# A change to a kernel

A Trainium2 kernel in Tile. Each change is traced through the code before it is run; then its result is given, and at the end why.

## The inputs

From the reference program:

~~~python
D_MODEL = 1024
BATCH = 1
SEQ = 1024
DEPTH = 2
GRID_W = 64
CTX_LEN = 256
N_MOD = 6
EPS = 1e-6
MLA_HEADS = 8
MLA_NOPE = 64
MLA_ROPE = 32
MLA_V = 64
MLA_Q_LORA = 256
MLA_KV_LORA = 128
ROPE_BASE = 10000.0
Q_BLOCK = 128
CONV_CH = 256
CONV_K = 31
HY_CH = 256
HY_ORDER = 2
HY_SHORT_K = 3
HY_EMB = 33
HY_BANDS = 16
HY_HID = 64
HY_DECAY_SLOW = 3.07
HY_DECAY_FAST = 15.35
MLA_OUT = MLA_HEADS * MLA_V
MIX_WIDTH = MLA_OUT + CONV_CH + HY_CH
OFF_KV = MLA_Q_LORA
OFF_CONV = OFF_KV + MLA_KV_LORA + MLA_ROPE
OFF_HY = OFF_CONV + 2 * CONV_CH
IN_COLS = OFF_HY + (HY_ORDER + 1) * HY_CH
N_EXPERTS = 16
EXPERT_FF = 1024
CAPACITY_FACTOR = 2
kernel_name = 'hybrid_mla_conformer_hyena_ec_block'
~~~

The reference program's inputs, by name, type and shape:

~~~text
x: float32 [1, 1024, 1024]
c: float32 [1, 1024]
ctx: float32 [1, 256, 1024]
c_ctx: float32 [1024]
mod_w: float32 [2, 1024, 6144]
mod_b: float32 [2, 6144]
norm1_g: float32 [2, 1024]
w_in: float32 [2, 1024, 1696]
q_a_g: float32 [2, 256]
w_q_b: float32 [2, 256, 768]
kv_a_g: float32 [2, 128]
w_kv_b: float32 [2, 128, 1024]
conv_dw_w: float32 [2, 31, 256]
conv_dw_b: float32 [2, 256]
conv_ln_g: float32 [2, 256]
conv_ln_b: float32 [2, 256]
hy_short_w: float32 [2, 3, 768]
hy_short_b: float32 [2, 768]
hy_w1: float32 [2, 33, 64]
hy_b1: float32 [2, 64]
hy_w2: float32 [2, 64, 64]
hy_b2: float32 [2, 64]
hy_w3: float32 [2, 64, 1024]
hy_sin_freq: float32 [2, 2, 64]
hy_decay: float32 [2, 256]
hy_skip: float32 [2, 2, 256]
group_norm_g: float32 [2, 1024]
w_out: float32 [2, 1024, 1024]
norm2_g: float32 [2, 1024]
router_w: float32 [2, 1024, 16]
w_gate: float32 [2, 16, 1024, 1024]
w_up: float32 [2, 16, 1024, 1024]
w_down: float32 [2, 16, 1024, 1024]
final_norm_g: float32 [1024]
~~~

## The kernel

This version passes the check below. Parts that the changes do not touch are left out, as marked.

~~~python
import math
from contextlib import ExitStack
from itertools import chain
from types import SimpleNamespace
import numpy as np
import concourse.bass as bass
import concourse.tile as tile
from concourse import bacc as _bacc
from concourse import mybir
from concourse.bass_utils import run_bass_kernel_spmd as _run
from concourse.masks import make_identity
F32 = mybir.dt.float32
# ... lines 13 to 17 left out
AX = mybir.AxisListType
EPS = 1e-6
ATT_SCALE = 96.0 ** -0.5
NPT = 16
NPT_RAW = 3
SLACK, DEN = (4, 4), (2, 2)
# ... lines 24 to 27 left out
    before = iter(())
# ... lines 29 to 35 left out
        for _ in before:
            yield
        before = part
    for _ in before:
        yield
class Kernel:
    def __init__(self, nc, tc, A, out, es, dbg=None):
        self.nc, self.tc, self.A, self.out, self.dbg = nc, tc, A, out, dbg or {}
        self.T, self.S, self.V, self.G = nc.tensor, nc.scalar, nc.vector, nc.gpsimd
        self.pp = None
        self.dp = es.enter_context(tc.tile_pool(name="dram", bufs=1, space=bass.MemoryType.DRAM))
        self.cp = es.enter_context(tc.tile_pool(name="const", bufs=1))
# ... lines 48 to 50 left out
    def pool(self, es, name, bufs=2, side=None):
# ... lines 52 to 57 left out
        def ps(tag, shape=(128, 512)):
            self.n += 1
            return pool.tile(list(shape), F32, name=f"{tag}{self.n}", tag=tag, bufs=tags[tag])
        return ps
    def t(self, pool, shape, dt, tag, bufs=None):
        self.n += 1
        return pool.tile(list(shape), dt, name=f"{tag}_{self.n}", tag=tag, bufs=bufs)
# ... lines 65 to 67 left out
    def hilo(self, hi, lo, src, eng=None):
        self.S.activation(hi, src, AF.Copy)
        (eng or self.V).tensor_tensor(lo, src, hi.bitcast(F32), ALU.subtract)
    def mm3(self, out, ah, al, bh, bl, first, last):
        mm = self.T.matmul
        mm(out, ah, bh, start=first, stop=False, skip_group_check=True)
        mm(out, ah, bl, start=False, stop=False, skip_group_check=True)
        return mm(out, al, bh, start=False, stop=last, skip_group_check=True)
    def mm(self, out, a, b, first=True, last=True):
        return self.T.matmul(out, a, b, start=first, stop=last, skip_group_check=True)
# ... lines 78 to 82 left out
        nc, A, cp = self.nc, self.A, self.cp
        self.ident = self.t(cp, [128, 128], F32, "ident")
# ... lines 85 to 87 left out
        self.ones = self.t(cp, [128, 64], F32, "ones")
# ... lines 89 to 99 left out
        self.yd = [[self.t(d, [n, 128, 1280], F32, f"yd{l}{n}") for n in (3, 1, 4)] for l in range(2)]
        self.xd = [self.t(d, [1024, 1024], F32, f"xd{l}") for l in range(2)]
        self.xc = self.t(d, [256, 1024], F32, "xc")
        self.hd = [self.t(d, [1280 - 256 * l, 1024], F32, f"hd{l}") for l in range(2)]
    def mod(self, l, P, ps):
        nc, A, V = self.nc, self.A, self.V
# ... lines 106 to 134 left out
        V = self.V
# ... lines 136 to 147 left out
    def filter_mlp(self, F, P, PL, ps, taps):
        nc, A, S, V, G = self.nc, self.A, self.S, self.V, self.G
# ... lines 150 to 170 left out
        for k, w in enumerate((w1, w2)):
            K = 128 if k else 33
# ... lines 173 to 189 left out
        A, S, V, G = self.A, self.S, self.V, self.G
# ... lines 191 to 218 left out
        nc, A, S, V, G = self.nc, self.A, self.S, self.V, self.G
# ... lines 220 to 238 left out
        P = pools[-1]
# ... lines 240 to 297 left out
    def filters(self):
        A = self.A
        with ExitStack() as es:
            M = self.pool(es, "mod", 2)
            F = {"f": self.pool(es, "taps", 1), "p": self.pool(es, "sums", 1)}
            ps = self.banks(es, macc=2, p=6)
            steps = chain(self.mod(0, M, ps), self.mod(1, M, ps))
# ... lines 305 to 310 left out
            units = [("pe", 0, 0, 0, 0), ("pe", 0, 1, 0, 1), ("pe", 1, 2, 0, 2), ("pe", 1, 3, 0, 3), ("pe", 2, 8, 2, 0)]
# ... lines 312 to 341 left out
    def win(self, l, M):
        nc, A, S, V, G = self.nc, self.A, self.S, self.V, self.G
        last = l == 1
        right = {} if last else {"side": "right"}
        with ExitStack() as es:
            H = self.pool(es, f"hT{l}", 1, **right)
            hh = self.t(H, [128, 8, 1280], F32R, "hTh")
            hl = self.t(H, [128, 8, 1280], F32R, "hTl")
            with ExitStack() as es2:
                if last:
                    PA = self.pool(es2, f"qka{l}", 1)
                    P = self.pool(es2, f"qkv{l}", 2)
                    PX = self.pool(es2, f"qkx{l}", 1)
                else:
                    PX = self.pool(es2, f"qkx{l}", 1)
                    PA = self.pool(es2, f"qka{l}", 1)
# ... lines 358 to 363 left out
                wh = self.t(PA, [128, 8, 448], F32R, "wth", bufs=1)
                wl = self.t(PA, [128, 8, 448], F32R, "wtl", bufs=1)
                for k in range(0, 8, 2):
                    wr = self.t(PA, [128, 1024], F32, "xin", bufs=2)[:, :896].rearrange("p (k n) -> p k n", k=2)
# ... lines 368 to 373 left out
                for g0, g1 in ((0, 4), (4, 8), (8, 10)):
                    ctx = g0 == 8
                    N = 128 * (g1 - g0)
                    xs = []
                    for i in range(g0, g1):
# ... lines 379 to 385 left out
                        sr = self.t(self.cp, [128, 2], F32, "st", bufs=4)
# ... lines 387 to 392 left out
                    for k in range(8):
# ... lines 394 to 396 left out
                        sl = slice(128 * g0, 128 * g0 + N)
# ... lines 398 to 403 left out
                    tq = [None if noq and f < 2 else ps("q") for f in range(4)]
                    for i in range(g0, g1):
                        p = ps("mm")
# ... lines 407 to 413 left out
                        if not noq:
                            S.activation(jk, p[:, 0:256], AF.Square, scale=1.0 / 16, accum_out=st[:, 0:1])
                        S.activation(jk[:, 0:128], p[:, 256:384], AF.Square, scale=128.0 ** -0.5, accum_out=st[:, 1:2])
                        self.rsqrt(r[:, int(noq):2], st[:, int(noq):2])
                        if not noq:
                            S.activation(u[:, 0:256], p[:, 0:256], AF.Copy, scale=r[:, 0:1])
                        S.activation(u[:, 256:384], p[:, 256:384], AF.Copy, scale=r[:, 1:2])
# ... lines 421 to 427 left out
                        for f in range(4):
                            if tq[f] is None:
                                continue
                            w = 128 if f < 3 else 32
                            self.T.transpose(tq[f][0:w, 128 * j:128 * j + 128], u[:, 128 * f:128 * f + w], self.ident)
                    for f in range(3):
                        if tq[f] is None:
                            continue
# ... lines 436 to 448 stand in the diff
                with self.tc.issue_after(self.scaled.ins):
                    V.memset(pad, 0.0)
                chunks = [(0, 512), (512, 512)] + ([] if last else [(1024, 256)])
                th = None
                for m in range(10):
                    wr = self.t(P, [128, 8, 128], F32, "wfr")
                    nc.sync.dma_start(wr, A["w_fm"][l][m])
                    wh = self.t(P, [128, 8, 128], F32R, "wfh")
                    wl = self.t(P, [128, 8, 128], F32R, "wfl")
                    self.hilo(wh, wl, wr)
                    pss = []
                    for c, N in chunks:
                        p = ps("mm")
                        for k in range(8):
                            self.mm3(p[:, :N], wh[:, k, :], wl[:, k, :], hh[:, k, c:c + N], hl[:, k, c:c + N], k == 0, k == 7)
                        pss.append(p)
                    if m in (0, 2):
                        th = self.t(P, [128, 1280], F32, "th")
                        for (c, N), p in zip(chunks, pss):
                            S.activation(th[:, c:c + N], p[:, :N], AF.Tanh, scale=0.5)
# ... lines 469 to 491 left out
        S, V, G = self.S, self.V, self.G
# ... lines 493 to 505 left out
    def conv(self, l, M, P, ps):
        nc, S, V = self.nc, self.S, self.V
        acc, w2 = M["cacc"], M["cw2"]
        for i in range(10 if l == 0 else 8):
# ... lines 510 to 520 left out
            V.tensor_scalar(xh, p[:, 0:256], mv[:, 0:1], r, ALU.subtract, ALU.mult)
            pb = ps("hx", (128, 2, 128))
            zz = self.t(P, [128, 3, 256], F32, "gt", bufs=2)[:, 0:1].rearrange("p a (b c) -> p (a b) c", b=2)
            for ct in range(2):
                self.T.transpose(pb[:, ct, :], xh[:, 128 * ct:128 * ct + 128], self.ident)
            for ct in range(2):
                S.activation(zz[:, ct, :], pb[:, ct, :], AF.Identity, bias=w2[:, ct, 33:34], scale=w2[:, ct, 32:33])
# ... lines 528 to 530 left out
            nc.sync.dma_start(self.yd[l][2][0:2, :, 128 * i:128 * i + 128].rearrange("c p t -> p c t"), zz)
    def mla(self, l, M):
        nc, A, S, V, G = self.nc, self.A, self.S, self.V, self.G
        last = l == 1
        with ExitStack() as es:
            P = self.pool(es, f"mla{l}", 2, **({} if last else {"side": "right"}))
            H = self.pool(es, f"hy{l}", 1)
            ps = self.banks(es, s=2, o=1, p=3, hx=1, ha=1)
# ... lines 539 to 563 stand in the diff
                    p = ps("p")[:, :256]
                    s = slice(128 * k, 128 * k + 128)
                    self.mm3(p, M["kvh"][:, s], M["kvl"][:, s], wh, wl, True, True)
# ... lines 567 to 605 stand in the diff
                        taken += 1
                        next(chain, None)
                for i, u in enumerate(w):
                    if n + 1 < len(units):
# ... lines 610 to 626 stand in the diff
                if h == 0:
                    self.conv(l, M, H, ps)
                    for _ in self.hyena(l, M, H, ps):
# ... lines 630 to 712 stand in the diff
                        st.sums[i] = pt
                        continue
                    sm = st.sums[i] if n > 1 else self.t(P, [128, 512], F32, "psum", bufs=3)
                    (V if tail and n > 8 else G).tensor_tensor(sm[:, :N], st.sums[i][:, :N], pt[:, :N], ALU.add)
                    st.sums[i] = sm
                if kt == kts[-1]:
                    st.out = self.t(P, [128, 512], F32, "ao", bufs=2)
                    S.activation(st.out[:, :N], st.o[:, :N], AF.Copy)
            u.score, u.pv = score, pv
            return u
        def finish():
            den = ps("p")
            for i in range(2):
                self.mm(den[64 * i:64 * i + 64, :N], self.ones, st.sums[i][:, :N])
            rd = self.t(P, [128, 512], F32, "rd", bufs=1)
            S.activation(rd[:, :N], den[:, :N], AF.Copy)
# ... lines 729 to 745 stand in the diff
        n = 1024 if last else 1280
# ... lines 747 to 759 stand in the diff
            self.hilo(T[(slice(None), 0) + sl], T[(slice(None), 1) + sl], p)
        def product(px, gt, u, w, y):
            x = px.rearrange("p (s c) -> p s c", s=2)
            m1 = self.t(P, [128, 2, 256], F32, "m1y", bufs=1)[:, :, :w]
            m2 = self.t(P, [128, 2, 256], F32, "m2y", bufs=1)[:, :, :w]
            re = gt[:, 0:3:2, :] if u == 0 else gt[:, 0:1, :].to_broadcast([128, 2, w])
            V.tensor_tensor(m1, x, re, ALU.mult)
            V.tensor_tensor(m2, x[:, ::-1, :], gt[:, 1:2, :].to_broadcast([128, 2, w]), ALU.mult)
            G.tensor_tensor(m1[:, 0], m1[:, 0], m2[:, 0], ALU.add)
            G.tensor_tensor(m1[:, 1], m1[:, 1], m2[:, 1], ALU.subtract)
            self.hilo(y[0], y[1], m1)
        def operands():
            return tuple(self.t(P, [128, 2, 256], F32R, f"y{x}", bufs=2) for x in "hl")
        def load_g(u, gd, o, c=slice(0, 256)):
            w = 3 if u == 0 else 2
            g = self.t(P, [128, 3, 256], F32, "gt", bufs=2)[:, :, c]
            nc.sync.dma_start(g[:, 0:w, :], gd[u, o, :, 0:w, c])
            return g
        def halves(o, blk):
            fw, ci, si = ((("C2", "S2"), "C2i", "S2i"), (("C4", "C4"), "C4", "C4"))[blk]
            T = self.t(P, [128, 2, 2, 2, 256], F32R, "hT", bufs=2)
# ... lines 781 to 829 left out
        def whole(o, ct, D):
            T = self.t(P, [128, 2, 4, 2, 128], F32R, "hT", bufs=2)
# ... lines 832 to 838 left out
            for j in range(4):
                g = load_g(4 + j, self.gd[l], o, slice(128 * ct, 128 * ct + 128))
                p = ps("hx")[:, 0:256]
                c = slice(128 * j, 128 * j + 128)
                for b in range(4):
                    self.mm3(p, D[b][0][:, 0, c], D[b][1][:, 0, c], T[:, 0, b], T[:, 1, b], b == 0, b == 3)
                if j % 2 == 0:
                    y = operands()
                ys.append([x[:, :, 128 * (j % 2):128 * (j % 2) + 128] for x in y])
                product(p, g, 4 + j, 128, ys[j])
                yield 0
            e, q = EO[:, ct, 0], EO[:, ct, 1]
            for s in range(2):
                acc = ps("ha")
                for j, (yh, yl) in enumerate(ys):
                    self.mm3(acc, yh[:, s], yl[:, s], D[j][0][:, 0], D[j][1][:, 0], j == 0, j == 3)
                if s == 0:
                    V.tensor_tensor(q, q, acc, ALU.add)
                    yield 1
                else:
                    V.tensor_tensor(e, e, acc[:, ::-1], ALU.add)
            y = v[:, ct]
            V.tensor_tensor(y[:, 0:512], e, q, ALU.add)
# ... lines 862 to 868 stand in the diff
        def context(o):
            T = self.t(P, [128, 2, 2, 256], F32R, "hT", bufs=2)
            da, db = table(A["k_dctx"][:, :, 0:3]), table(A["k_dctx"][:, :, 3:6])
            dc = [tuple(x[:, m % 3] for x in (da, db)[m // 3]) for m in range(6)]
            for ct in range(2):
                s = v[:, ct, 1024:1280]
                V.tensor_tensor(cx[:, 0, ct], s[:, 0:128], s[:, 255:127:-1], ALU.add)
                V.tensor_tensor(cx[:, 1, ct], s[:, 0:128], s[:, 255:127:-1], ALU.subtract)
            p = ps("hx", (128, 2, 256))
            for i in range(2):
                for ct in range(2):
                    self.T.transpose(p[:, i, 128 * ct:128 * ct + 128], cx[:, i, ct], self.ident)
            split(T, p, ())
            yield 0
            y = []
            for u, cd, sd, dc_, ds_ in ((0, 0, 1, 0, 1), (1, 2, 3, 1, 0)):
                g = load_g(u, self.gdc, o)
                p = ps("hx")
                for s, m, i in ((0, cd, dc_), (1, sd, ds_)):
                    self.mm3(p[:, 256 * s:256 * s + 256], dc[m][0], dc[m][1], T[:, 0, i], T[:, 1, i], True, True)
                y.append(operands())
                product(p, g, u, 256, y[u])
                yield 0
            pq = ps("ha")
            for u, ic, is_ in ((0, 4, 5), (1, 2, 3)):
                yh, yl = y[u]
                for ct in range(2):
                    c = slice(128 * ct, 128 * ct + 128)
                    for s, m in ((0, ic), (1, is_)):
                        a = 256 * ct + 128 * (s if u == 0 else 1 - s)
# ... lines 899 to 905 stand in the diff
                S.activation(a, pq[:, 256 * ct + 128:256 * ct + 256], AF.Copy)
                b = pq[:, 256 * ct:256 * ct + 128]
                y = v[:, ct, 1024:1280]
                V.tensor_tensor(y[:, 0:128], b, a, ALU.add)
                V.tensor_tensor(y[:, 255:127:-1], b, a, ALU.subtract)
                V.tensor_tensor(y, y, x[:, ct], ALU.mult)
            yield 1
        def parts(o):
            for ct in range(2):
                V.tensor_tensor(fe[:, ct], v[:, ct, 511::-1], v[:, ct, 512:1024], ALU.add)
                V.tensor_tensor(v[:, ct, 0:512], v[:, ct, 0:512], v[:, ct, 1023:511:-1], ALU.subtract)
            for blk in range(2):
                yield halves(o, blk)
            D = [table(A["k_C45"][:, :, b:b + 1, :]) for b in range(4)]
            for ct in range(2):
                yield whole(o, ct, D)
            if not last:
                yield context(o)
        for o in range(2):
            yield from lap(parts(o))
        for ct in range(2):
            nc.sync.dma_start(self.yd[l][2][2 + ct][:, :n], v[:, ct, :n])
    def wout(self, l, R):
        nc, A, S, V, G = self.nc, self.A, self.S, self.V, self.G
        last = l == 1
        nt = 8 if last else 10
        W = 128 if last else 256
        with ExitStack() as es:
            PO = self.pool(es, f"woo{l}", 1)
            if last:
                P = self.pool(es, f"woy{l}", 2)
                PW = self.pool(es, f"wow{l}", 1)
                PX = self.pool(es, f"wox{l}", 2)
            else:
                PW = self.pool(es, f"wow{l}", 1)
                P = self.pool(es, f"woy{l}", 2)
                PX = self.pool(es, f"wox{l}", 2, side="right")
# ... lines 943 to 947 left out
            wh, wl = [None] * 8, [None] * 8
            def row():
                return self.t(PO, [128, 1024], F32, "xres", bufs=3)
            def weights(ks, pool):
                for k in ks:
                    wr = row()
                    nc.sync.dma_start(wr, A["w_o"][l][:, k, :])
                    wh[k], wl[k] = (self.t(pool, [128, 1024], F32R, f"wo{x}{k}", bufs=1) for x in "hl")
                    S.activation(wh[k], wr, AF.Copy, scale=gn[:, k:k + 1])
                    V.scalar_tensor_tensor(wl[k], wr, gn[:, k:k + 1], wh[k].bitcast(F32), ALU.mult, ALU.subtract)
            groups = ((0, 4, 512), (4, 6, 256), (6, 8, 256))
            Y, T = {}, {}
# ... lines 960 to 986 left out
            def product(y, g, c, d, bank="mm"):
                a, b, _ = groups[g]
                p = ps(bank)
                yh, yl, _ = y
# ... lines 991 to 1007 left out
            def heads(i):
                s = int(i >= 8)
                c = 128 * i % W
                t, y = T[i], Y[128 * i - c]
                r = scales(y[2], c, (0,))
                x = row()
                if l == 0:
                    src = A["x"][128 * i:128 * i + 128] if not s else A["ctx"][128 * (i - 8):128 * (i - 8) + 128]
                else:
                    src = self.stream(0, i)
                nc.sync.dma_start(x, src)
                for c2 in range(2):
                    d = slice(512 * c2, 512 * c2 + 512)
                    p = product(y, 0, c, d)
                    V.scalar_tensor_tensor(t[:, d], p, r, t[:, d], ALU.mult, ALU.add)
                    (G if s else V).tensor_tensor(t[:, d], t[:, d], rows[2, s][:, d], ALU.mult)
                    (G if s else V).tensor_tensor(x[:, d], t[:, d], x[:, d], ALU.add)
                nc.sync.dma_start(self.stream(l, i), x)
                h = self.t(PX, [128, 1024], F32, "h2")
                s1 = self.t(PX, [128, 1], F32, "s1")
                r1 = self.t(PX, [128, 1], F32, "r1")
                S.activation(h, x, AF.Square, scale=1.0 / 32, accum_out=s1)
                R["normed"] = self.rsqrt(r1, s1)
                hT = self.t(PX, [128, 8, 128], F32, "h2T")
                for b in range(2):
                    d = slice(512 * b, 512 * b + 512)
                    V.scalar_tensor_tensor(h[:, d], x[:, d], r1, rows[4, s][:, d], ALU.mult, ALU.mult)
                    V.tensor_tensor(h[:, d], h[:, d], rows[3, s][:, d], ALU.add)
                    p = ps("tp", (128, 4, 128))
                    for k in range(4):
                        self.T.transpose(p[:, k, :], h[:, 128 * (4 * b + k):128 * (4 * b + k) + 128], self.ident)
                    S.activation(hT[:, 4 * b:4 * b + 4, :], p, AF.Copy)
                nc.sync.dma_start(self.hd[l][128 * i:128 * i + 128], h)
                pl = ps("rt")
                for k in range(8):
                    j = k % 4
                    self.mm(pl[32 * j:32 * j + 32, 0:128], rw[:, k, :], hT[:, k, :], k < 4, k >= 4)
                lp = self.t(PX, [128, 128], F32, "lpart")
                V.tensor_copy(lp, pl[:, 0:128])
                pl2 = ps("rt")
                self.mm(pl2[:, 0:16], lp, sel16)
                V.tensor_copy(R["lg"][:, i, :], pl2[:, 0:16])
# ... lines 1050 to 1073 left out
            if not last:
                ar, wk = (self.t(PX, [16, 256], F32, n, bufs=1) for n in ("arc", "wkc"))
# ... lines 1076 to 1078 left out
    def affinities(self, R, s):
        S, V = self.S, self.V
# ... lines 1081 to 1083 left out
        mx = self.t(R["pool"], [128, n], F32, f"rmx{s}")
# ... lines 1085 to 1092 left out
        G = self.G
# ... lines 1094 to 1100 left out
        V = self.V
# ... lines 1102 to 1116 left out
        V.tensor_copy(R["slot"][:, 8:10, :].rearrange("p a b -> p (a b)"), p[:, :32])
        self.selected(R, 1)
    def route(self, R, ps, tag, P):
        V = self.V
        self.affinities(R, 0)
        flat = lambda x: x.rearrange("p a b -> p (a b)")
        ar, wk, so, mv, a, b, th = (P[:, 128 * j:128 * j + 128] for j in range(7))
# ... lines 1124 to 1172 left out
        V.tensor_copy(flat(R["slot"][:, 0:8, :]), p[:, 0:128])
        self.selected(R, 0)
    def moe(self, l, R):
        nc, A, S, V, G = self.nc, self.A, self.S, self.V, self.G
        last = l == 1
        with ExitStack() as es:
            PA = self.pool(es, f"moa{l}", 1)
            if last:
                PM = self.pool(es, f"mob{l}", 1)
# ... lines 1182 to 1185 left out
            else:
                PB = self.pool(es, f"raw{l}", 1)
                PM = P = self.pool(es, f"moe{l}", 2)
# ... lines 1189 to 1259 left out
            def weights(nm, e, kh, after=None):
                w = large()
                if after is not None:
                    V.tensor_copy(w[:, 0, 0:1], after)
                nc.sync.dma_start(w, A[nm][l, e].rearrange("(p k) n -> p k n", k=8)[:, 4 * kh:4 * kh + 4, :])
                return w
            def product(w, kh, x, accs, early=0):
                for kk in range(4):
                    wh = self.t(PM, [128, 1024], F32R, "mwh", bufs=4 if last else 6)
                    wl = self.t(PM, [128, 1024], F32R, "mwl", bufs=4 if last else 6)
# ... lines 1270 to 1295 left out
            def hidden(e):
# ... lines 1297 to 1303 left out
                hl = self.t(P, [128, 8, 128], F32R, *(("xl", 2) if last else ("hl2", 1)))
# ... lines 1305 to 1420 left out
    def run(self, stop=None):
# ... lines 1422 to 1426 left out
        self.nc.gpsimd.dma_start(self.iota, self.A["k_iota"])
        self.half = self.t(self.cp, [64, 1], F32, "half")
        self.nc.gpsimd.dma_start(self.half, self.A["k_half"])
        self.filters()
        for l in range(2):
# ... lines 1432 to 1438 stand in the diff
                     "qh": self.t(MP, [128, 2, 1280], F32R, "qh"), "ql": self.t(MP, [128, 2, 1280], F32R, "ql"),
                     "tab": self.t(MP, [128, 1024], F32, "tab")}
                self.win(l, M)
                if stop == f"win{l}":
                    return
# ... lines 1444 to 1446 left out
            with ExitStack() as es:
                RP = self.pool(es, f"rt{l}", 1)
                R = {"pool": RP, "lg": self.t(RP, [128, 10, 16], F32, "lg"), "aff": self.t(RP, [128, 10, 16], F32, "aff"),
                     "slot": self.t(RP, [128, 10, 16], F32, "slot"), "rhs": self.t(RP, [128, 10, 16, 4], F32R, "rhs")}
                for nm in ("same", "before"):
                    R[nm] = self.t(RP, [128, 128], F32, f"rows_{nm}")
                    self.nc.sync.dma_start(R[nm], self.A["k_" + nm])
                self.wout(l, R)
                if stop == f"wo{l}":
                    return
                self.moe(l, R)
# ... lines 1458 to 1466 left out
def _mat(a):
    t, f = a.shape
    return np.stack([p.reshape(t // 128, 128, f).transpose(1, 0, 2) for p in _parts(a)], axis=1).copy()
def _constants():
# ... lines 1471 to 1473 left out
    s16 = np.zeros((128, 16), np.float32)
# ... lines 1475 to 1478 left out
    k["k_iota"] = np.tile(ii(1, 129, dtype=np.float32), (128, 1))
    k["k_tid"] = ii(1280, dtype=np.float32).reshape(10, 128).T.copy()
    r, e = np.divmod(ii(128), 16)
    k["k_same"] = (e[:, None] == e).astype(np.float32)
    k["k_before"] = ((e[:, None] == e) & (r[:, None] < r)).astype(np.float32)
    k["k_half"] = np.repeat(ii(2, dtype=np.float32) - 2048, 32)[:, None].copy()
    row, col = np.repeat(ii(16, dtype=np.float32), 64), np.tile(ii(64, dtype=np.float32), 16)
    inv = np.float32(10000.0) ** (-ii(0, 16, 2, dtype=np.float32) / np.float32(16))
    ang = np.stack([row[:, None] * inv, col[:, None] * inv], axis=1).astype(np.float32)
# ... lines 1488 to 1497 stand in the diff
        f32 = np.float32
        t = np.linspace(0.0, 1.0, n, dtype=f32)
        w = (f32(2.0 * math.pi) * ii(n, dtype=f32) / f32(n)).astype(f32)
        f = np.linspace(1e-4, 15, 16, dtype=f32)
        fw = (w[:, None] * f[None, :]).astype(f32)
        z = np.concatenate([t[:, None], np.cos(fw), -np.sin(fw)], axis=-1).astype(f32)
        a = ii(n // 2)
        pos = np.concatenate([a, np.where(a == 0, n // 2, n - a)])
        zs.append(z[pos].T)
        ts.append(-t[pos].reshape(n // 128, 128).T)
    k["k_zT"] = np.concatenate(zs, axis=1).copy()
    k["k_tneg"] = np.concatenate(ts, axis=1).copy()
# ... lines 1510 to 1524 left out
        return np.stack([_mat(m) for m in outs])
# ... lines 1526 to 1539 left out
    def dct(h):
# ... lines 1541 to 1544 left out
        mm = np.where(m == 0, h, m)
# ... lines 1546 to 1555 left out
    k["k_dctx"] = np.concatenate([_mat(m) for m in (c2, s2, c4, s4, c2i, s2i)], axis=2).copy()
    return k
_SWAP = np.concatenate([np.concatenate([ii + 8 + np.arange(8), ii + np.arange(8)]) for ii in (0, 16)])
def arrays(**I):
    I = {k: np.ascontiguousarray(np.asarray(v)) for k, v in I.items()}
    L = 2
    a = {"x": I["x"].reshape(1024, 1024), "ctx": I["ctx"].reshape(256, 1024)}
    a["cc"] = np.stack([I["c"].reshape(128, 8), I["c_ctx"].reshape(128, 8)], axis=2).copy()
# ... lines 1564 to 1567 left out
    kr = 384
    tm = np.concatenate([w[:, :, 0:416], w[:, :, kr:kr + 32][:, :, _SWAP]], axis=2)
    a["w_tm"] = tm.reshape(L, 128, 8, 448).copy()
    fm = [672, 416, 800, 544] + [928 + 128 * j for j in range(6)]
# ... lines 1572 to 1581 stand in the diff
    a["conv_cols"] = cw.reshape(L, 2, 128, 35).transpose(0, 2, 1, 3).copy()
    hs = np.concatenate([I["hy_short_w"].transpose(0, 2, 1), I["hy_short_b"][..., None]], axis=2)
    a["hy_short"] = hs.reshape(L, 6, 128, 4).transpose(0, 2, 1, 3).copy()
    f = I["hy_sin_freq"]
    a["hy_cols"] = np.stack([I["hy_b1"], f[:, 0], I["hy_b2"], f[:, 1]], axis=2).copy()
    a["gn_cols"] = I["group_norm_g"].reshape(L, 8, 128).transpose(0, 2, 1).copy()
    a["w_o"] = I["w_out"].reshape(L, 8, 128, 1024).transpose(0, 2, 1, 3).copy()
    a["router_w"] = I["router_w"].reshape(L, 8, 128, 16).transpose(0, 2, 1, 3).copy()
# ... lines 1590 to 1594 left out
    A = {n: nc.dram_tensor(f"in_{n}_dram", v.shape, mybir.dt.from_np(v.dtype), kind="ExternalInput").ap()
         for n, v in a.items()}
# ... lines 1597 to 1601 left out
~~~

## The check

Each version is built for the chip and then run in the instruction-level simulator with its race detector on. The run must end, and the outputs must be finite and agree with the reference within bounds. A version can fail by a data race, a semaphore race, a deadlock, NaN or inf, wrong values, a read of memory that it has not written, or a refusal by the build. The simulator fills memory that was never written with NaN and refuses most reads of bytes that still belong to an earlier tile. Tile gives a tile its slot at its first write; tiles of one tag take their slots in the order in which the code first writes them, while other ready work may be reordered; a deadlock over slots is found when the kernel is built. The race detector takes semaphore waits and drains, with what follows from them, as order. Queue order serves between TensorE's matmuls and transposes, except in the row-tile case below; on another engine it does not order a compute instruction's write after an earlier compute instruction's read, whatever the distance. It also counts as data races, when nothing orders them, two engines on one PSUM bank and 32-partition quadrant, reads included; two matmuls from different row tiles of one tiling mode into one bank and quadrant; and two Pool instructions in which different Q7 cores both read or both write the same 16 partitions, the cores being counted from each operand's start partition. A wait on an engine's compute instruction covers its earlier compute instructions. Most reads of SBUF or PSUM bytes last written under another tensor's name are refused, padding included.

## Change 1, to the kernel above

~~~diff
--- before.py
+++ after.py
@@ -436,13 +436,17 @@
                         dh, dl = (M["qh"][:, f, sl], M["ql"][:, f, sl]) if f < 2 else (M["kvh"][:, sl], M["kvl"][:, sl])
                         S.activation(dh, tq[f][:, :N], AF.Copy, scale=gq[:, f:f + 1])
                         V.scalar_tensor_tensor(dl, tq[f][:, :N], gq[:, f:f + 1], dh.bitcast(F32), ALU.mult, ALU.subtract)
-                    S.activation(M["kr"][64:96, sl], tq[3][0:32, :N], AF.Copy)
-                    V.tensor_tensor(M["kr"][96:128, sl], tq[3][0:32, :N], M["kr"][64:96, sl].bitcast(F32), ALU.subtract)
+                    ks = M["ks"]
+                    S.activation(ks[0:32, sl], tq[3][0:32, :N], AF.Copy)
+                    S.activation(ks[64:96, sl], tq[3][0:32, :N], AF.Copy)
+                    V.tensor_tensor(ks[32:64, sl], tq[3][0:32, :N], ks[0:32, sl].bitcast(F32), ALU.subtract)
             with ExitStack() as es2:
                 P = self.pool(es2, f"wfm{l}", 2)
                 ps = self.banks(es2, mm=8)
                 nc.scalar.dma_start(M["tab"], A["k_tab"])
                 self.heads(l, 0, M)
+                G.memset(M["ks"][96:128, :].bitcast(F32), 0.0)
+                V.tensor_scalar(M["ks"][96:100, :], M["ks"][96:100, :].bitcast(F32), -1.0, None, ALU.add)
                 sc = self.t(P, [128, 6, 4], F32, "scols", bufs=1)
                 nc.sync.dma_start(sc, A["hy_short"][l])
                 pad = M["pad"]
@@ -539,25 +543,16 @@
             tab = M["tab"]
             def operand(nm, n):
                 return tuple(self.t(P, [128, n], F32R, f"{nm}{x}", bufs=1) for x in "hl")
-            Qs, Ks, Cs = [], [], []
-            for i in range(2):
-                Qs.append(operand(f"Q{i}", 1024))
-                Ks.append(operand(f"K{i}", 1280))
-                Cs.append(None if last else operand(f"QC{i}", 256))
-            def fixed(i):
-                K = Ks[i]
-                S.activation(K[0][64:96, :], M["kr"][64:96, :].bitcast(F32), AF.Copy)
-                S.activation(K[1][64:96, :], M["kr"][96:128, :].bitcast(F32), AF.Copy)
-                G.memset(K[0][96:128, :].bitcast(F32), 1.0)
-                G.memset(K[1][96:128, :].bitcast(F32), 0.0)
-                for Q in (Qs[i], Cs[i]):
-                    for x in Q or ():
-                        G.memset(x[96:128, :].bitcast(F32), 0.0)
+            Ks = [operand(f"K{i}", 1280) for i in range(2)]
+            Qs = [(operand(f"Q{i}", 512), operand(f"R{i}", 512)) for i in range(2)]
+            Cs = None if last else (operand("QC", 256), operand("RC", 256))
+            def fixed(Q):
+                for x in Q[1]:
+                    G.memset(x[96:128, :].bitcast(F32), 0.0)
             Vt = [None] * 10
-            self.turned = {}
             def values(i):
                 wr = self.t(P, [128, 512], F32, "rd", bufs=1)[:, :256]
-                wh, wl = (self.t(M["pool"], [128, 2, 128], F32R, f"wq{x}", bufs=1).rearrange("p a b -> p (a b)") for x in "hl")
+                wh, wl = (self.t(P, [128, 2, 256], F32R, f"wq{x}", bufs=1)[:, 0] for x in "hl")
                 nc.sync.dma_start(wr, A["w_v"][l][:, 256 * i:256 * i + 256])
                 self.hilo(wh, wl, wr)
                 for k in range(10):
@@ -567,39 +562,46 @@
                     v = Vt[k] = self.t(P, [128, 256], F32, f"Vt{k}", bufs=1)
                     S.activation(v, p, AF.Copy)
                     yield
-            def prepare(h):
-                K, Q, QC = Ks[h % 2], Qs[h % 2], Cs[h % 2]
-                if h == 0:
-                    fixed(0)
-                elif h == 1:
-                    with self.tc.issue_after(self.turned[0].ins):
-                        fixed(1)
-                yield from self.queries(P, ps, l, h, M, Q, QC, tab)
-                yield from self.keys(P, ps, l, h, M, K)
-                yield from self.largest(P, ps, K, Q, 1024, 0, 1280, h == 0)
-                if QC:
-                    yield from self.largest(P, ps, K, QC, 256, 1024, 256, h == 0)
+            def prepare(g, c):
+                K, Q = Ks[g % 2], Qs[c]
+                if g == 0:
+                    fixed(Q)
+                    if c and Cs:
+                        fixed(Cs)
+                first = g == c == 0
+                if c == 0:
+                    yield from self.weights(P, l, g, M)
+                yield from self.queries(P, ps, l, M, Q, 512 * c, 512, tab)
+                if first:
+                    self.turned = self.rotated
+                if c == 0:
+                    yield from self.keys(P, ps, l, M, K)
+                elif Cs:
+                    yield from self.queries(P, ps, l, M, Cs, 1024, 256, tab)
+                yield from self.largest(P, ps, M, K, Q, 512, 0, 1280, first)
+                if c and Cs:
+                    yield from self.largest(P, ps, M, K, Cs, 256, 1024, 256, False)
             windows = []
-            for h in range(8):
-                w = []
-                if h % 2 and not last:
-                    w += self.attend(P, ps, l, [(h - 1 + j, Ks[j], Cs[j], 0, 256, 1024) for j in range(2)], Vt, range(8, 10))
-                w += self.attend(P, ps, l, [(h, Ks[h % 2], Qs[h % 2], c, 512, c) for c in (0, 512)], Vt, range(10))
-                windows.append(w)
+            for g in range(4):
+                for c in range(2):
+                    w = []
+                    if c and not last:
+                        w += self.attend(P, ps, l, M, g, Ks[g % 2], Cs, 1024, 256, Vt, range(8, 10))
+                    windows.append(w + self.attend(P, ps, l, M, g, Ks[g % 2], Qs[c], 512 * c, 512, Vt, range(10)))
             units = [u for w in windows for u in w]
             vals = values(0)
-            for i, _ in enumerate(prepare(0)):
-                if i >= 6:
+            for i, _ in enumerate(prepare(0, 0)):
+                if i >= 7:
                     next(vals, None)
             for _ in vals:
                 pass
-            units[0].score(0)
-            units[0].score(1)
+            units[0].score()
             n, later = 0, []
             for h, w in enumerate(windows):
-                chain, steps = (prepare(h + 1), 33 if last else 38) if h < 7 else (iter(()), 0)
+                g, c = (h + 1) // 2, (h + 1) % 2
+                chain, steps = (prepare(g, c), (16 if last else 20) if c else 19) if h < 7 else (iter(()), 0)
                 vals, valued = values(1) if h == 3 else None, 0
-                taken, slots = 0, 3 * len(w) - SLACK[l]
+                taken, slots = 0, 2 * len(w) - SLACK[l]
                 def slot(j):
                     nonlocal taken
                     while taken < steps * (j + 1) / slots:
@@ -610,17 +612,15 @@
                         if i == len(w) - 1:
                             for _ in chain:
                                 pass
-                        units[n + 1].score(0)
-                        slot(3 * i)
-                        units[n + 1].score(1)
-                    slot(3 * i + 1)
+                        units[n + 1].score()
+                    slot(2 * i)
                     u.pv()
                     while vals and i >= len(w) - 8 and valued <= u.kt:
                         valued += 1
                         next(vals)
                     if u.finish:
                         later.append((n + DEN[l], u.finish))
-                    slot(3 * i + 2)
+                    slot(2 * i + 1)
                     while later and later[0][0] <= n:
                         later.pop(0)[1]()
                     n += 1
@@ -630,83 +630,106 @@
                         pass
             for _, f in later:
                 f()
-    def queries(self, P, ps, l, h, M, Q, QC, tab):
-        nc, A, S, V, G = self.nc, self.A, self.S, self.V, self.G
-        wr = M["wq"]
-        wh = self.t(M["pool"], [128, 2, 128], F32R, "wqh", bufs=1)
-        wl = self.t(M["pool"], [128, 2, 128], F32R, "wql", bufs=1)
-        self.hilo(wh, wl, wr)
-        kr, kh, kl = M["wk"], self.t(M["pool"], [128, 64], F32R, "wkh", bufs=1), self.t(M["pool"], [128, 64], F32R, "wkl", bufs=1)
-        self.hilo(kh, kl, kr)
-        M["wkhl"] = kh, kl
-        if h < 7:
+    def weights(self, P, l, g, M):
+        wh, wl = (self.t(P, [128, 2, 256], F32R, f"wq{x}", bufs=1) for x in "hl")
+        self.hilo(wh, wl, M["wq"])
+        kh, kl = (self.t(P, [128, 128], F32R, f"wk{x}", bufs=1) for x in "hl")
+        self.hilo(kh, kl, M["wk"])
+        M["wqhl"], M["wkhl"] = (wh, wl), (kh, kl)
+        if g < 3:
             with self.tc.issue_after(self.loaded.ins):
-                self.heads(l, h + 1, M)
-        for c, N in ((0, 512), (512, 512), (1024, 256))[: 3 if QC else 2]:
-            p = ps("p")
-            s = slice(c, c + N)
-            for k in range(2):
-                self.mm3(p[:, :N], wh[:, k, :], wl[:, k, :], M["qh"][:, k, s], M["ql"][:, k, s], k == 0, k == 1)
-            if c < 1024:
-                tq = self.t(P, [96, 512], F32, "tq", bufs=1)
-                t2 = self.t(P, [96, 512], F32, "tq2", bufs=1)
-                V.tensor_tensor(tq, p[0:96, :], tab[0:96, s], ALU.mult)
-                V.tensor_tensor(t2[64:96, :], p[96:128, :], tab[96:128, s], ALU.mult)
-                self.turned[h] = G.tensor_tensor(tq[64:96, :], tq[64:96, :], t2[64:96, :], ALU.add)
-                self.hilo(Q[0][0:96, s], Q[1][0:96, s], tq)
-            else:
-                self.hilo(QC[0][0:96, :], QC[1][0:96, :], p[0:96, :N])
-            yield
-    def keys(self, P, ps, l, h, M, K):
+                self.heads(l, g + 1, M)
+        yield
+    def queries(self, P, ps, l, M, Q, c, N, tab):
+        S, V, G = self.S, self.V, self.G
+        wh, wl = M["wqhl"]
+        s = slice(c, c + N)
+        p = ps("p")
+        for k in range(2):
+            self.mm3(p[:, :N], wh[:, k, 0:128], wl[:, k, 0:128], M["qh"][:, k, s], M["ql"][:, k, s], k == 0, k == 1)
+        self.hilo(Q[0][0], Q[0][1], p[:, :N])
+        yield
+        p = ps("p")
+        for k in range(2):
+            self.mm3(p[:, :N], wh[:, k, 128:256], wl[:, k, 128:256], M["qh"][:, k, s], M["ql"][:, k, s], k == 0, k == 1)
+        tq = self.t(P, [128, 512], F32, "ao", bufs=2)[0:64, :N]
+        if c < 1024:
+            t2 = self.t(P, [128, 512], F32, "rd", bufs=1)[0:64]
+            V.tensor_tensor(tq, p[0:64, :], tab[0:64, s], ALU.mult)
+            V.tensor_tensor(t2, p[64:128, :], tab[64:128, s], ALU.mult)
+            self.rotated = G.tensor_tensor(tq, tq, t2, ALU.add)
+        else:
+            S.activation(tq, p[0:64, :N], AF.Copy)
+        for j, (one, two, low) in enumerate(((0, 32, 64), (64, 32, 0))):
+            r, x = Q[1][j], tq[32 * j:32 * j + 32, :]
+            S.activation(r[one:one + 32, :], x, AF.Copy)
+            S.activation(r[two:two + 32, :], x, AF.Copy)
+            V.tensor_tensor(r[low:low + 32, :], x, r[one:one + 32, :].bitcast(F32), ALU.subtract)
+        yield
+    def keys(self, P, ps, l, M, K):
         wh, wl = M["wkhl"]
         for c, N in ((0, 512), (512, 512), (1024, 256)):
             p = ps("p")
             s = slice(c, c + N)
-            self.mm3(p[0:64, :N], wh, wl, M["kvh"][:, s], M["kvl"][:, s], True, True)
-            self.hilo(K[0][0:64, s], K[1][0:64, s], p[0:64, :N])
+            self.mm3(p[:, :N], wh, wl, M["kvh"][:, s], M["kvl"][:, s], True, True)
+            self.hilo(K[0][:, s], K[1][:, s], p[:, :N])
             yield
-    def largest(self, P, ps, K, Q, nq, k0, nk, first):
-        V = self.V
+    def largest(self, P, ps, M, K, Q, nq, k0, nk, first):
+        V, G = self.V, self.G
         qt = nq // 128
+        ks, (Qn, R) = M["ks"], Q
         kch = [(c, min(512, k0 + nk - c)) for c in range(k0, k0 + nk, 512)]
-        mx = self.t(P, [128, 8, 3], F32, "mx")
+        mx = self.t(P, [128, 2, 4, 3], F32, "mx")
+        G.memset(R[1][96:100, :].bitcast(F32), 0.0)
         for n, (c, N) in enumerate(kch):
             for q in range(qt):
-                p = ps("sspp"[q % 4] if first else "p")
-                self.mm(p[:, :N], Q[0][0:96, 128 * q:128 * q + 128], K[0][0:96, c:c + N])
-                V.tensor_reduce(mx[:, q, n:n + 1], p[:, :N], AX.X, ALU.max)
+                s = slice(128 * q, 128 * q + 128)
+                pp = [ps("sp"[q % 2] if first else "p") for _ in range(2)]
+                for j in (1, 0):
+                    r = slice(64 * j, 64 * j + 64)
+                    self.mm(pp[j][:, :N], Qn[0][r, s], K[0][r, c:c + N], True, False)
+                for j in (1, 0):
+                    r = slice(64 * j, 64 * j + 64)
+                    self.mm(pp[j][:, :N], R[j][r, s], ks[r, c:c + N], False, True)
+                for j in range(2):
+                    V.tensor_reduce(mx[:, j, q, n:n + 1], pp[j][:, :N], AX.X, ALU.max)
                 yield
-        m1 = self.t(P, [128, 8], F32, "m1")
-        V.tensor_reduce(m1[:, :qt], mx[:, :qt, :len(kch)], AX.X, ALU.max)
-        self.negated = V.tensor_scalar(m1[:, :qt], m1[:, :qt], -1.0, None, ALU.mult)
+        m1 = self.t(P, [128, 2, 4], F32, "m1")
+        self.negated = V.tensor_reduce(m1[:, :, :qt], mx[:, :, :qt, :len(kch)], AX.X, ALU.max)
         yield
-        for c in range(0, nq, 512):
-            N = min(512, nq - c)
-            p = ps("p")
-            for q in range(c // 128, (c + N) // 128):
-                self.T.transpose(p[0:1, 128 * q - c:128 * q - c + 128], m1[:, q:q + 1], self.ident)
-            self.S.activation(Q[0][96:97, c:c + N], p[0:1, :N], AF.Copy)
-            yield
-    def attend(self, P, ps, l, lanes, Vt, kts):
+        p = ps("p")
+        for j in range(2):
+            self.T.transpose(p[0:qt, 128 * j:128 * j + 128], m1[:, j, :qt], self.ident)
+        for j in range(2):
+            V.tensor_tensor(R[j][96:96 + qt, :].rearrange("p (a b) -> p a b", a=qt),
+                            p[0:qt, 128 * j:128 * j + 128].unsqueeze(1).to_broadcast([qt, qt, 128]),
+                            self.ident[0:qt, 0:qt].unsqueeze(2).to_broadcast([qt, qt, 128]), ALU.mult)
+        yield
+    def attend(self, P, ps, l, M, g, K, Q, at, N, Vt, kts):
         nc, S, V, G = self.nc, self.S, self.V, self.G
-        N = lanes[0][4]
-        tail = lanes[0][0] == lanes[1][0] == 7
+        tail = g == 3 and at == 512
+        ks, (Qn, R) = M["ks"], Q
         st = SimpleNamespace(o=None, sums=[None, None])
         def unit(n, kt):
             u = SimpleNamespace(kt=kt, pts=[None, None], finish=None)
             s = slice(128 * kt, 128 * kt + 128)
-            def score(i):
-                _, K, Q, c, _, _ = lanes[i]
-                p = ps("s")
-                self.scored = self.mm3(p[:, :N], K[0][:, s], K[1][:, s], Q[0][:, c:c + N], Q[1][:, c:c + N], True, True)
-                pt = u.pts[i] = self.t(P, [128, 512], F32, "pt", bufs=6)
-                S.activation(pt[:, :N], p[:, :N], AF.Exp, scale=ATT_SCALE)
+            def score():
+                p = [ps("s") for _ in range(2)]
+                for i, (a, b) in enumerate(((0, 0), (0, 1), (1, 0))):
+                    for j in (1, 0):
+                        r = slice(64 * j, 64 * j + 64)
+                        self.mm(p[j][:, :N], K[a][r, s], Qn[b][r, :N], i == 0, False)
+                for j in range(2):
+                    self.scored = self.mm(p[j][:, :N], ks[:, s], R[j][:, :N], False, True)
+                for j in range(2):
+                    pt = u.pts[j] = self.t(P, [128, 512], F32, "pt", bufs=6)
+                    S.activation(pt[:, :N], p[j][:, :N], AF.Exp, scale=ATT_SCALE)
             def pv():
                 if n == 0:
                     st.o = ps("o")
                 with self.tc.high_priority(400), self.tc.issue_after(self.scored.ins):
                     for i, pt in enumerate(u.pts):
-                        c = 64 * (lanes[i][0] % 4)
+                        c = 64 * ((2 * g + i) % 4)
                         self.mm(st.o[64 * i:64 * i + 64, :N], Vt[kt][:, c:c + 64], pt[:, :N], n == 0, kt == kts[-1])
                 for i, pt in enumerate(u.pts):
                     if n == 0:
@@ -729,17 +752,15 @@
             V.reciprocal(rd[:, :N], rd[:, :N])
             o = st.out
             V.tensor_tensor(o[:, :N], o[:, :N], rd[:, :N], ALU.mult)
-            for i, (hd, _, _, _, _, at) in enumerate(lanes):
-                r = 64 * (hd % 2)
-                nc.sync.dma_start(self.yd[l][hd // 6][hd // 2 % 3][r:r + 64, at:at + N], o[64 * i:64 * i + 64, :N])
+            nc.sync.dma_start(self.yd[l][g // 3][g % 3][:, at:at + N], o[:, :N])
         us = [unit(n, kt) for n, kt in enumerate(kts)]
         us[-1].finish = finish
         return us
-    def heads(self, l, h, M):
-        M["wk"] = self.t(M["pool"], [128, 64], F32, "wk")
-        M["wq"] = self.t(M["pool"], [128, 2, 128], F32, "wq")
-        self.nc.sync.dma_start(M["wk"], self.A["w_k"][l][h])
-        self.nc.sync.dma_start(M["wq"], self.A["w_q"][l][h])
+    def heads(self, l, g, M):
+        M["wk"] = self.t(M["pool"], [128, 128], F32, "wk")
+        M["wq"] = self.t(M["pool"], [128, 2, 256], F32, "wq")
+        self.nc.sync.dma_start(M["wk"], self.A["w_k"][l][g])
+        self.nc.sync.dma_start(M["wq"], self.A["w_q"][l][g])
     def hyena(self, l, M, P, ps):
         nc, A, S, V, G = self.nc, self.A, self.S, self.V, self.G
         last = l == 1
@@ -747,13 +768,13 @@
         MP = M["pool"]
         v = self.t(MP, [128, 2, 1295], F32, "cacc")
         nc.sync.dma_start(v[:, :, :n], self.zd[l][0:2, :, :n].rearrange("h p t -> p h t"))
-        fe = self.t(MP, [128, 1280], F32, "kr")[:, :1024].rearrange("p (c t) -> p c t", c=2)
+        fe = self.t(P, [128, 2, 512], F32, "fe", bufs=1)
         pad = self.t(MP, [128, 2, PADW], F32, "pad").rearrange("p a b -> p (a b)")
         EO = pad[:, 0:2048].rearrange("p (c s t) -> p c s t", c=2, s=2)
         cx = pad[:, 2048:2048 + 512].rearrange("p (s c t) -> p s c t", s=2, c=2)
         def table(src):
             t = self.t(P, [128, 2, 512], F32R, "ht", bufs=6)[:, :, :src.shape[2] * src.shape[3]].rearrange("p h (k m) -> p h k m", k=src.shape[2])
-            with self.tc.issue_after(self.turned[0].ins):
+            with self.tc.issue_after(self.turned.ins):
                 G.dma_start(t, src)
             return t[:, 0], t[:, 1]
         def split(T, p, sl):
@@ -862,7 +883,7 @@
             V.tensor_tensor(y[:, 1023:511:-1], e, q, ALU.subtract)
             for h in range(2):
                 s = slice(512 * h, 512 * h + 512)
-                x = self.t(P, [128, 512], F32, "hg", bufs=1)
+                x = self.t(P, [128, 3, 256], F32, "gt", bufs=2)[:, 0:2].rearrange("p a b -> p (a b)")
                 nc.sync.dma_start(x, self.zd[l][2 + 2 * o + ct][:, s])
                 V.tensor_tensor(y[:, s], y[:, s], x, ALU.mult)
             yield 1
@@ -899,7 +920,7 @@
                         self.mm3(pq[:, a:a + 128], yh[:, s, c], yl[:, s, c], dc[m][0], dc[m][1], u == 0 and s == 0 and ct == 0, u == 1)
                 if u == 0:
                     yield 1
-            x = self.t(P, [128, 512], F32, "hg", bufs=1).rearrange("p (c t) -> p c t", c=2)
+            x = self.t(P, [128, 3, 256], F32, "gt", bufs=2)[:, 0:2]
             nc.sync.dma_start(x, self.zd[l][2 + 2 * o:4 + 2 * o, :, 1024:1280].rearrange("h p t -> p h t"))
             for ct in range(2):
                 a = cx[:, 0, ct]
@@ -1432,7 +1453,7 @@
             self.side = ("left", "right")[l]
             with ExitStack() as es:
                 MP = self.pool(es, f"mix{l}", 1)
-                M = {"pool": MP, "kr": self.t(MP, [128, 1280], F32R, "kr"),
+                M = {"pool": MP, "ks": self.t(MP, [128, 1280], F32R, "ks"),
                      "pad": self.t(MP, [128, 2, PADW], F32, "pad"), "cacc": self.t(MP, [128, 2, 1295], F32, "cacc"),
                      "cw": self.t(MP, [128, 2, 35], F32, "cw"), "cw2": self.t(MP, [128, 2, 35], F32, "cw2"),
                      "kvh": self.t(MP, [128, 1280], F32R, "kvh"), "kvl": self.t(MP, [128, 1280], F32R, "kvl"),
@@ -1488,10 +1509,7 @@
     cos, sin = np.cos(ang), np.sin(ang)
     cr = np.stack([cos, cos], axis=2).reshape(1024, 32)
     sr = np.stack([-sin, sin], axis=2).reshape(1024, 32)
-    tab = np.ones((128, 1024), np.float32)
-    tab[64:96] = cr.T
-    tab[96:128] = sr.T
-    k["k_tab"] = tab
+    k["k_tab"] = np.concatenate([cr.T, cr.T, sr.T, sr.T]).astype(np.float32)
     k["k_ropek"] = np.stack([x.reshape(8, 128, 32).transpose(1, 0, 2) for x in (cr, sr)], axis=1).copy()
     zs, ts = [], []
     for n in (1024, 256):
@@ -1572,10 +1590,11 @@
     a["w_fm"] = np.stack([w[:, :, c:c + 128].reshape(L, 128, 8, 128) for c in fm], axis=1).copy()
     a["qkv_g"] = np.concatenate([I["q_a_g"].reshape(L, 2, 128), I["kv_a_g"][:, None]], axis=1).transpose(0, 2, 1).copy()
     wq = I["w_q_b"].reshape(L, 2, 128, 8, 96)
-    wq = np.concatenate([wq, wq[..., 64:96][..., _SWAP]], axis=-1)
+    rope = wq[..., 64:96].reshape(L, 2, 128, 4, 2, 32)
+    wq = np.concatenate([x.reshape(L, 2, 128, 4, -1) for x in (wq[..., :64], rope, rope[..., _SWAP])], axis=-1)
     a["w_q"] = wq.transpose(0, 3, 2, 1, 4).copy()
     wkv = I["w_kv_b"].reshape(L, 128, 8, 2, 64)
-    a["w_k"] = wkv[:, :, :, 0].transpose(0, 2, 1, 3).copy()
+    a["w_k"] = wkv[:, :, :, 0].reshape(L, 128, 4, 128).transpose(0, 2, 1, 3).copy()
     a["w_v"] = wkv[:, :, :, 1].reshape(L, 128, 512).copy()
     cw = np.concatenate([I["conv_dw_w"].transpose(0, 2, 1), I["conv_dw_b"][..., None], I["conv_ln_g"][..., None],
                          I["conv_ln_b"][..., None], np.zeros((L, 256, 1), np.float32)], axis=2)
~~~

### Trace

1. The diff, hunk by hunk.
   - win: `kr` becomes `ks` [128,1280]: rows 0-31 and 64-95 hi, 32-63 low, 96-127 zeros, then -1 in rows 96-99.
   - mla setup: `Q{i}`, `R{i}` (512 columns), `QC`, `RC`, `K{i}`. `values` now takes `wqh`/`wql` from P with shape [128,2,256], bufs=1.
   - prepare and windows: now per pair g and half c, 8 windows; the counters change.
   - queries, keys, largest, attend: head pairs on row halves, banks `s`, `p`, `o`. `weights` allocates `wqh`, `wql`, `wkh`, `wkl` in P, bufs=1.
   - finish, heads: one store per pair; `wk` [128,128], `wq` [128,2,256].
   - hyena: `fe` is its own tile, `hg` becomes `gt`.
   - run, constants, arrays: `ks`, `k_tab`, `w_q`, `w_k` are laid out per pair.

2. Host layouts. `w_q` holds 128 nope columns (2 heads × 64), 64 rope and 64 swapped: 256. `k_tab` is cos, cos, sin, sin: 4 × 32 = 128 rows. In `queries` the second product puts rope in p rows 0-63 and swapped rope in 64-127, matching `tab[0:64]` and `tab[64:128]`. `w_k` gives head 2g in columns 0-63 and 2g+1 in 64-127, as K's rows are read. The values agree.

3. Do ks and R multiply correctly? For j=0, R has hi at 0-31, hi at 32-63, low at 64-95; against ks hi, low, hi this gives hi·hi + hi·lo + lo·hi. For j=1, R has low at 0-31, hi at 32-63 and hi at 64-95: the same three terms. Rows 96-99 hold the maxima one-hot by query tile, times -1. In `largest`, j=1 reads R[1][64:128], which includes rows 96-99; `G.memset(R[1][96:100, :].bitcast(F32), 0.0)` clears them first. For Cs, qt=2, and rows 98-99 stay zero from `fixed(Cs)`. This closes.

4. Is every row of ks written before it is read? Rows 0-95 are written for all three column groups in both layers; `G.memset(M["ks"][96:128, :]...)` covers the rest, under the same tile. Yes.

5. Row tiles and banks. In `score`, the K=64 products for j=1 and j=0 go to different `s` banks, so no bank receives both row tiles of the 64-row mode within a unit. The next unit takes those slots only after the Exp reads release them. `largest` does the same, with `tensor_reduce` as the reader. No conflict appears between two row tiles of one mode.

6. Operand legality. `V.tensor_tensor(r[low:low + 32, :], x, r[one:one + 32, :].bitcast(F32), ...)` with j=1 has x in SBUF at partition 32 and r at 64. These are two SBUF inputs in different quadrants. The Trainium skill's VectorE page says that the compiler back end refuses `tensor_tensor` with differing start partitions (NCC_IBIR297). Tile itself accepts such an instruction and adds waits for the hang, so a refusal would come only after scheduling. It stays open as a second fault.

7. Slots of the weight tiles. `weights` writes `wh, wl = (self.t(P, [128, 2, 256], F32R, f"wq{x}", bufs=1) ...)` and keeps them in `M["wqhl"]`. `values` allocates `self.t(P, [128, 2, 256], F32R, f"wq{x}", bufs=1)[:, 0]`. Both use pool P and tags `wqh`/`wql`, one slot each. Is the g=0 tile finished when `values(0)` wants the slot?

8. The first trips by hand. `prepare(0, 0)`, yield 0: `weights(0)` takes the `wqh` and `wql` slots. Yields 1-2: `queries` for Qs[0] reads them. Yields 3-5: keys. From yield 6: largest. At i=7 `next(vals, None)` starts `values(0)`, whose `self.hilo(wh, wl, wr)` is the first write of a second `wqh`. The loop, then `for _ in vals`, emits all ten `p = ps("p")[:, :256]` products.

9. The readers of the g=0 tile. Window 0 has `g, c = (0 + 1) // 2, (0 + 1) % 2` = 0, 1, so its chain is `prepare(0, 1)`. With c=1 `weights` is not called, and `queries` executes `wh, wl = M["wqhl"]`, still the g=0 tiles, for Qs[1]. In layer 0 it does so again for Cs. These reads come in the code after all of `values(0)`. A tile's release depends on all its accessors, so the only `wqh` slot is not free until these matmuls have run.

10. Can those matmuls go ahead of `values(0)`? They write `p = ps("p")`, and tiles of tag `p` are first written in code order. The ten `p` tiles of `values(0)` precede the `p` of `queries` for Qs[1]. The first of the ten is written by `self.mm3(p, M["kvh"][:, s], M["kvl"][:, s], wh, wl, True, True)`, which needs the `wh` of `values(0)`. That gives this cycle:
    - the `wqh` write of `values(0)` waits for release of the g=0 `wqh`;
    - the release waits for `queries` in `prepare(0, 1)`;
    - those queries wait for their `p` tile;
    - that tile waits for the `p` tiles of `values(0)`, hence for the blocked write.

    More banks of `p` would not matter, because first-write order alone holds it.

11. Did the old code avoid this? Its `prepare(h)` called `queries` once, which allocated `wqh` and read it for all column chunks in its first yields. `values(0)` started at i>=6, after those reads, and `prepare(1)` allocated a new `wqh`. No old tile was read after a newer one of its tag was written. The change splits the readers across two windows, so this ordering is lost.

12. The same at window 3: its chain is `prepare(2, 0)`, whose `weights(2)` is emitted in the first slot. `values(1)` starts at i=4 of 12 in layer 0, or i=2 of 10 in layer 1. `prepare(2, 1)` in window 4 still reads the g=2 tiles. A second cycle of the same form.

13. Remaining places. `wkh` is read only in `keys`, within the c=0 chain, so its slot closes. The `ao` and `rd` borrowings in `queries` are written and read within one yield. `fe` is now separate from `ks`, as it must be while attention reads `ks`. SBUF changes in layer 0's mix, mla and hy pools come to about +1.75 KiB (gone: `tq`, `tq2`, `hg`, the mix-pool `wq`/`wk` halves; added: larger halves and raw weights, `fe`). The total cannot be formed from the printed lines.

14. Ranking. The slot cycle in layer 0's first preparation exists on every schedule, and is met when Tile allocates slots. The quadrant mismatch of step 6 would be met only later, in the back end. The forecast is a deadlock over the `wqh`/`wql` slots, found at build.

Verdict before the run: it deadlocks (chance of passing: 4 in 100).

### Result

The version deadlocked.

~~~text
DeadlockException: Deadlock detected!
Tile wq_1137_5678 (needed by I-5680, InstDMACopy from kernel.py::763) is waiting for a slot of tag 'wq' of pool 'mix0' (bufs=1); all of that tag's slots are held by wq_668_3614.
Tile wk_1323_6449 (needed by I-6451, InstDMACopy from kernel.py::762) is waiting for a slot of tag 'wk' of pool 'mix0' (bufs=1); all of that tag's slots are held by wk_1136_5677.
Tile wqh_682_3681 (needed by I-3684, InstActivation from kernel.py::69) is waiting for a slot of tag 'wqh' of pool 'mla0' (bufs=1); all of that tag's slots are held by wqh_663_3605.
Tile wkh_1321_6445 (needed by I-6447, InstActivation from kernel.py::69) is waiting for a slot of tag 'wkh' of pool 'mla0' (bufs=1); all of that tag's slots are held by wkh_1134_5673.
Tile s731_3848 (needed by I-3849, InstMatmult from kernel.py::77) is waiting for a slot of tag 's' of pool 'psum646' (bufs=2); all of that tag's slots are held by s726_3833, s727_3834.
If the tiles on a line above must be live at the same time, raise bufs= for their tag or give some of them another tag.
  line 1617, in kernel: with tile.TileContext(nc, schedule_with_timeline_sim=True) as tc, ExitStack() as es:
~~~

## Trying a fix

Steps 7 to 10 found it: wqh_663 is the g=0 tile and wqh_682 that of values(0). The other four lines likely follow. Step 12 repeats it for values(1). This repair takes another slot; tag pt adds no space. The mismatch of step 6 is mended too.

~~~diff
--- before.py
+++ after.py
@@ -553,5 +553,6 @@
             def values(i):
                 wr = self.t(P, [128, 512], F32, "rd", bufs=1)[:, :256]
-                wh, wl = (self.t(P, [128, 2, 256], F32R, f"wq{x}", bufs=1)[:, 0] for x in "hl")
+                w = self.t(P, [128, 512], F32R, "pt", bufs=6)
+                wh, wl = w[:, 0:256], w[:, 256:512]
                 nc.sync.dma_start(wr, A["w_v"][l][:, 256 * i:256 * i + 256])
                 self.hilo(wh, wl, wr)
@@ -661,5 +662,5 @@
         else:
             S.activation(tq, p[0:64, :N], AF.Copy)
-        for j, (one, two, low) in enumerate(((0, 32, 64), (64, 32, 0))):
+        for j, (one, two, low) in enumerate(((0, 32, 64), (32, 64, 0))):
             r, x = Q[1][j], tq[32 * j:32 * j + 32, :]
             S.activation(r[one:one + 32, :], x, AF.Copy)
~~~

The query weights keep their slot through both halves, so both cycles open. Before the first score all six pt slots are free. In window 3 values(1) starts at n=2 of its attend, where two units hold four slots; the fifth serves the weights until the last product. Pool space does not grow through this patch. The remaining risk is the unformed SBUF total and races that the deadlock hid. Chance of passing: 70 in 100.

The patched version passed the check.

The run confirms that the slot cycles of both `values` calls are gone in both layers; the patched version was not run on a chip. The first hunk cures the fault and keeps the head pairs. It gives up one of six `pt` slots while `values` runs, so fewer Exp results can wait there. The second hunk swaps two equal copies; it is not proven needed.

## Why change 1 failed

Two rules decide it. A slot passes on only after the last reader of its tile, and tiles of one tag are first written in code order, so queries later in the code cannot take a `p` bank ahead of the value products. The first stands in step 9, the second in the check's text. Before the change, one call of `queries` read its weights for every column chunk before `values` wrote that tag.

On a chip. The build stops while the instructions are being ordered, so no program exists and nothing reaches a chip.

The trace in hindsight. The forecast was right; steps 7 to 10 decided it. Steps 8 and 12 hold on a recount: `values(0)` at i=7, and i=4 of 12 or i=2 of 10 for `values(1)`. Step 12's second cycle was not met, since the build stopped on the first. The trace did not foresee the `wq`, `wk`, `wkh` and `s` lines, which are likely downstream; its step 13 is still right that `wkh` makes no cycle of its own. The patch adds no tag and enlarges no slot, so its passing also settles the space total that step 13 left open: it fits. The patched version does not test step 14's refusal in the back end, because it no longer has the operands of step 6.

To carry over. When a tile's readers are split across later chains or windows, count the newer tiles of its tag that the code writes before the last of those readers. With `bufs=1` the first of them waits for that reader; with more, one of them waits only while all of that tag's slots are held. Then check that the reader does not wait in turn on that write, for instance through the first-write order of another shared tag such as a PSUM bank.
